# A change to a kernel

A Trainium2 kernel in Tile for eight cores. Each change is traced through the code before it is run; then its result is given, and at the end why.

## The inputs

From the reference program:

~~~python
D_MODEL = 1024
BATCH = 1
SEQ = 256
DEPTH = 2
N_MIXERS = 2
HEAD_DIM = 64
MIX_WIDTH = D_MODEL
MEM_HEADS = 4
MEM_WIDTH = MEM_HEADS * HEAD_DIM
TOK_WIDTH = MIX_WIDTH - MEM_WIDTH
MEM_LEN = 256
S5_GROUP_CH = 16
S5_GROUPS = TOK_WIDTH // S5_GROUP_CH
S5_STATE = 64
DT_MIN = 0.001
DT_MAX = 0.1
MOBA_HEADS = TOK_WIDTH // HEAD_DIM
MOBA_BLOCK = 256
MOBA_TOPK = 3
Q_CHUNK = 32
FFN_HIDDEN = -(-(8 * D_MODEL) // (3 * 256)) * 256
N_S5_LAYERS = (DEPTH + 1) // 2
N_MOBA_LAYERS = DEPTH // 2
RMS_EPS = 1e-6
NEG_INF = -1e30
kernel_name = "hybrid_s5_moba_memory_trunk"
~~~

The reference program's inputs, by name, type and shape, before any split over the cores:

~~~text
x: bfloat16 [1, 256, 1024]
mem: bfloat16 [1, 256, 1024]
mem_norm_g: bfloat16 [1024]
w_mem_kv: bfloat16 [1024, 512]
mix_norm_g: bfloat16 [2, 1024]
s5_w_in: bfloat16 [1, 1024, 1024]
s5_lambda_re: bfloat16 [1, 48, 64]
s5_lambda_im: bfloat16 [1, 48, 64]
s5_log_dt: bfloat16 [1, 48]
s5_b_re: bfloat16 [1, 48, 64, 16]
s5_b_im: bfloat16 [1, 48, 64, 16]
s5_c_re: bfloat16 [1, 48, 16, 64]
s5_c_im: bfloat16 [1, 48, 16, 64]
s5_d: bfloat16 [1, 768]
s5_w_glu: bfloat16 [1, 768, 768]
s5_b_glu: bfloat16 [1, 768]
moba_w_in: bfloat16 [1, 1024, 2560]
w_out: bfloat16 [2, 1024, 1024]
ffn_norm_g: bfloat16 [2, 1024]
w_gate: bfloat16 [2, 1024, 2816]
w_up: bfloat16 [2, 1024, 2816]
w_down: bfloat16 [2, 2816, 1024]
final_norm_g: bfloat16 [1024]
~~~

## The kernel

This version passes the check below. Parts that the changes do not touch are left out, as marked.

~~~python
import numpy as np
import concourse.bass as bass
import concourse.tile as tile
from concourse import mybir
from concourse.masks import make_identity
BF = mybir.dt.bfloat16
F16 = mybir.dt.float16
F32 = mybir.dt.float32
ALU = mybir.AluOpType
ACTF = mybir.ActivationFunctionType
AX = mybir.AxisListType
ET = mybir.EngineType
ALL = ("core_a", "core_b", "hbm")
GROUPS = [list(range(8))]
EPS = 1e-6
MAGIC = 12582912.0
TWO_PI = 6.283185307179586
HT = ((0, 128), (128, 128), (256, 96))
def input_shard_spec():
    return {
        "mem": (None, ALL, None),
        "s5_lambda_re": (None, ALL, None),
# ... lines 23 to 34 left out
        "w_up": (None, None, ALL),
        "w_down": (None, ALL, None),
    }
def _core_table():
    slopes = 2.0 ** (-8.0 * (np.arange(12) + 1) / 12)
    t = np.zeros((8, 202), np.float32)
    for c in range(8):
        h0 = c + c // 2
        t[c, 0:2] = slopes[h0:h0 + 2]
        t[c, 2 + c] = 1.0
        na = 64 if c % 2 == 0 else 32
        t[c, 10:10 + na] = 1.0
        t[c, 106 + na:202] = 1.0
    return t
def _lane_table():
    p = np.arange(128)
    tok = 4 * (p % 32) + p // 32
    t = np.zeros((128, 32 + 128 + 256), np.float32)
    t[p, p % 16] = 1.0
    t[:, 32:160] = (p[:, None] % 32) == (p[None, :] % 32)
    d = tok[:, None] - tok[None, :]
    t[:, 160:288] = 128 + d
    t[:, 288:416] = np.where(d >= 0, d, 1e30)
    return t
def kernel(tc, ins, outs):
    nc = tc.nc
    V, A, P, T, S = nc.vector, nc.scalar, nc.gpsimd, nc.tensor, nc.sync
    out = outs[0]
    core_tab = nc.inline_tensor(_core_table(), name="core_tab")
    lane_tab = nc.inline_tensor(_lane_table(), name="lane_tab")
    x = ins["x"][0]
    mem = ins["mem"][0]
    def after(dma, ins_):
        if ins_ is not None:
            tc.add_manual_dep(dma.ins, ins_.ins.name, mybir.DependencyInfo(mybir.DependencyClass.Sync, mybir.DependencyReason.DATA), reason="load pacing")
        return dma
    with (
        tc.sbuf_pool(name="wts", bufs=1) as wp,
        tc.sbuf_pool(name="act", bufs=1) as sp,
        tc.sbuf_pool(name="rot", bufs=2) as rp,
        tc.psum_pool(name="ps", bufs=1) as pp,
    ):
        def sb(shape, dt, name):
            return sp.tile(shape, dt, name=name)
        def rot(shape, dt, tag, bufs=2):
            return rp.tile(shape, dt, name=tag, tag=tag, bufs=bufs)
        def ps_mm(shape, name, dt=F32):
            return pp.tile(shape, dt, name=name, tag="mm", bufs=4)
        def ps_tp(shape, name, dt=BF):
            return pp.tile(shape, dt, name=name, tag="tp", bufs=2)
        jk = pp.tile([128, 512], F32, name="jk", tag="jk", bufs=1)
        fill = wp.tile([128, 512], BF, name="fill")
        V.memset(fill[:], 0.0)
        def busy(n):
            for _ in range(n):
                T.matmul(jk[:], fill[:, 0:128], fill[:], start=True, stop=True)
        def ps_sm(shape, name, dt=F32):
            return pp.tile(shape, dt, name=name, tag="sm", bufs=1)
        def kcols(w, start, n):
            return w.rearrange("(k p) n -> p k n", p=128)[:, :, bass.ds(start, n)]
# ... lines 95 to 102 left out
        bglu = sb([96, 1], BF, "bglu")
        gfr = sb([4, 256], BF, "gfr")
        win = wp.tile([128, 8, 160], BF, name="win")
        wkv = wp.tile([128, 8, 96], BF, name="wkv")
        wglu = wp.tile([96, 8, 96], BF, name="wglu")
        wo = [wp.tile([128, 8, 128], BF, name=f"wo{l}") for l in range(2)]
        wgu = [wp.tile([128, 8, 2, 352], BF, name=f"wgu{l}") for l in range(2)]
        wd = [wp.tile([128, 3, 1024], BF, name=f"wd{l}") for l in range(2)]
        ctab = wp.tile([128, 202], F32, name="ctab")
        lane = wp.tile([128, 416], F32, name="lane")
        wmo = wp.tile([128, 8, 416], BF, name="wmo")
        gfin = wp.tile([128, 256], F32, name="gfin")
        S.dma_start(out=xm[32:64, :], in_=mem)
        A.dma_start(out=ldt[:], in_=ins["s5_log_dt"][0].rearrange("(a b) -> b a", b=2))
        A.dma_start(out=prow[0:3, :], in_=ins["s5_lambda_re"][0].rearrange("(a b) p -> a (b p)", b=2))
        A.dma_start(out=prow[3:6, :], in_=ins["s5_lambda_im"][0].rearrange("(a b) p -> a (b p)", b=2))
        A.dma_start(out=grow[0:16, :], in_=ins["mix_norm_g"].rearrange("l (k p) -> (l k) p", p=128))
        pid = nc.sync.partition_id()
        S.dma_start(out=xm[0:32, :], in_=x.rearrange("(h c j) n -> h j c n", h=2, j=4)[bass.ds(pid // 4, 1), bass.ds(pid % 4, 1)].rearrange("a b c n -> (a b c) n"))
        warm = sb([128, 1], F32, "warm")
        V.memset(warm[:], 0.0)
        A.activation(warm[:], warm[:], ACTF.Exp)
        for ri, sfx in enumerate(("re", "im")):
            S.dma_start(out=bc[:, ri], in_=ins["s5_b_" + sfx][0].rearrange("(a b) p c -> (b p) a c", b=2))
        S.dma_start(out=grow[16:24, :], in_=ins["mem_norm_g"].rearrange("(k p) -> k p", p=128))
        S.dma_start(out=grow[24:26, :], in_=ins["ffn_norm_g"][:, :])
        for ri, sfx in enumerate(("re", "im")):
            S.dma_start(out=cc[:, ri, 0, :], in_=ins["s5_c_" + sfx][0].rearrange("g c p -> (g c) p"))
        S.dma_start(out=d_t[:], in_=ins["s5_d"][0].rearrange("(a q) -> q a", a=3))
        S.dma_start(out=win[:, :, 0:96], in_=kcols(ins["s5_w_in"][0], pid * 96, 96))
        S.dma_start(out=ctab[:], in_=core_tab[bass.ds(pid, 1), :].to_broadcast([128, 202]))
        tail = []
        def paced(dep, out_, in_):
            d = S.dma_start(out=out_, in_=in_)
            after(d, dep)
            if len(tail) >= 6:
                after(d, tail[-6])
            tail.append(d)
        def load_mem(dep):
            paced(dep, win[:, :, 96:160], kcols(ins["s5_w_in"][0], (pid // 2) * 64 + 768, 64))
            paced(dep, wkv[:, :, 0:64], kcols(ins["w_mem_kv"], (pid // 2) * 64, 64))
            paced(dep, wkv[:, :, 64:96], kcols(ins["w_mem_kv"], pid * 32 + 256, 32))
            paced(dep, bglu[:], ins["s5_b_glu"].rearrange("o n -> n o"))
            paced(dep, wglu[:], ins["s5_w_glu"][0].rearrange("(k p) n -> p k n", p=96))
            for h in range(2):
                paced(dep, xo[:, h, :], x[128 * h:128 * h + 128, bass.ds(pid * 128, 128)].rearrange("(c j) n -> j c n", j=4))
        def load_wo(dep, l):
            paced(dep, wo[l][0:96, 0:4], ins["w_out"][l, 0:384].rearrange("(k p) n -> p k n", p=96))
            paced(dep, wo[l][0:96, 4:8], ins["w_out"][l, 384:768].rearrange("(k p) n -> p k n", p=96))
            paced(dep, wo[l][96:128], ins["w_out"][l, 768:1024].rearrange("(k p) n -> p k n", p=32))
        def load_gu(dep, l, i):
            for q in range(4):
                paced(dep, wgu[l][:, 2 * q:2 * q + 2, i, :], ins[("w_gate", "w_up")[i]][l].rearrange("(k p) n -> p k n", p=128)[:, 2 * q:2 * q + 2, :])
        def load_wd(dep, l):
            for j in range(2):
                paced(dep, wd[l][:, j, :], ins["w_down"][l, 128 * j:128 * j + 128, :])
            paced(dep, wd[l][0:96, 2, :], ins["w_down"][l, 256:352, :])
        def load_tabs(dep):
            paced(dep, lane[:], lane_tab[:, :])
            paced(dep, gfr[:], ins["final_norm_g"].rearrange("(q n) -> q n", q=4))
        mw = ins["moba_w_in"][0]
        def load_mo(dep):
            for o, n, st in ((0, 128, (pid + pid // 2) * 64), (128, 128, (pid + pid // 2) * 64 + 768),
                             (256, 96, pid * 96 + 1536), (352, 64, (pid // 2) * 64 + 2304)):
                for q in range(2):
                    paced(dep, wmo[:, 4 * q:4 * q + 4, o:o + n], kcols(mw, st, n)[:, 4 * q:4 * q + 4, :])
        ident = wp.tile([128, 128], BF, name="ident")
        make_identity(nc, ident[:])
        ntab = wp.tile([128, 73], F32, name="ntab")
# ... lines 172 to 174 left out
        gm = wp.tile([128, 2], F32, name="gm")
# ... lines 176 to 178 left out
        ones1 = wp.tile([128, 1], BF, name="ones1")
        V.memset(ones1[:], 1.0)
        mhalf = wp.tile([128, 2], F32, name="mhalf")
        V.memset(mhalf[:], -0.5)
        p1 = sb([128, 2, 3, 65], BF, "p1")
        p2 = sb([128, 2, 3, 65], BF, "p2")
        V.memset(p1[:, :, :, 0:1], 0.0)
        V.memset(p2[:, :, :, 0:1], 0.0)
        cfa = [sb([128, 3, 8, 32], BF, f"cfa{ri}") for ri in range(2)]
        for ri in range(2):
            V.memset(cfa[ri][:, :, 0:3, :], 0.0)
        sel2 = wp.tile([2, 128], BF, name="sel2")
        V.tensor_copy(sel2[:].rearrange("p (b q) -> p b q", b=2), ident[0:2, 0:2].unsqueeze(2).to_broadcast([2, 2, 64]))
        sel4 = wp.tile([4, 128], BF, name="sel4")
        V.tensor_copy(sel4[:].rearrange("p (b q) -> p b q", b=4), ident[0:4, 0:4].unsqueeze(2).to_broadcast([4, 4, 32]))
        identh = wp.tile([128, 128], F16, name="identh")
        V.tensor_copy(identh[:], ident[:])
        nident = wp.tile([128, 128], F16, name="nident")
        V.tensor_scalar_mul(nident[:], ident[:], -1.0)
        identf = wp.tile([128, 128], F32, name="identf")
        V.tensor_copy(identf[:], ident[:])
        rep32 = wp.tile([32, 4, 32], BF, name="rep32")
        V.tensor_copy(rep32[:], ident[0:32, 0:32].unsqueeze(1).to_broadcast([32, 4, 32]))
        ag_h = [sb([128, 8, 256], F16, f"ag_h{i}") for i in range(2)]
        ag_y = [sb([96, 8, 128], F16, f"ag_y{h}") for h in range(2)]
        ag_m = [[sb([128, 8, 128], F16, f"ag_m{l}{h}") for h in range(2)] for l in range(2)]
        ag_x = [[sb([128, 8, 128], F16, f"ag_x{l}{h}") for h in range(2)] for l in range(3)]
        ag_s = [[sb([128, 8, 1], F32, f"ag_s{l}{h}") for h in range(2)] for l in range(3)]
        rs_0 = [sb([128, 8, 128], F16, f"rs_0{h}") for h in range(2)]
        rs_1 = [sb([128, 1024], F16, f"rs_1{h}") for h in range(2)]
        ag_o = [sb([128, 8, 256], BF, f"ag_o{h}") for h in range(2)]
        recvs = ag_h + ag_y + ag_m[0] + ag_m[1] + ag_x[0] + ag_x[1] + ag_x[2] + ag_s[0] + ag_s[1] + ag_s[2] + rs_0 + rs_1 + ag_o
        with (
            tc.collective(replica_groups=GROUPS, shared_outs=[t[:] for t in recvs], sems=len(recvs)) as cc_,
            tc.manual_schedule(engines={ET.PE, ET.Activation, ET.DVE, ET.Pool}),
        ):
            sem_of = {id(t): s for t, s in zip(recvs, cc_.sems)}
            def gather(dst, src):
                s = sem_of[id(dst)]
                inc = cc_.remote_dma_broadcast_einops(dst[:], src, remote_sem=s, repeat="R p f -> S p R f")
                cc_.wait_inc(s, inc, acquire=[dst[:]])
            def alltoall(dst, src, pat, **kw):
                s = sem_of[id(dst)]
                inc = cc_.remote_dma_broadcast_einops(dst[:], src, remote_sem=s, rearrange=pat, **kw)
                cc_.wait_inc(s, inc, acquire=[dst[:]])
            def rstd_from(ss, r):
                t = rot([128, 1], F32, "rstd_t", 4)
                V.tensor_scalar(t[:], ss, 1.0 / 1024, EPS, ALU.mult, ALU.add)
                P.tensor_tensor(r, t[:], mhalf[:, 0:1], op=ALU.pow)
            rT = ps_sm([128, 6], "rT", BF)
            dps = ps_mm([128, 3], "dps")
            T.matmul(dps[:], sel2[:], ldt[:], start=True, stop=True)
            T.transpose(rT[:], prow[:], ident[0:6, 0:6])
            dt = sb([128, 3], F32, "dt")
            A.activation(dt[:], dps[:], ACTF.Exp)
            lam = sb([128, 2, 3], F32, "lam")
            V.tensor_copy(lam[:].rearrange("p a b -> p (a b)"), rT[:])
            ld = sb([128, 2, 3], F32, "ld")
            V.tensor_tensor(ld[:], lam[:], dt[:].unsqueeze(1).to_broadcast([128, 2, 3]), op=ALU.mult)
            ssx = sb([64, 1], F32, "ssx")
            junk = sb([64, 1024], BF, "junk")
            A.activation(junk[:], xm[:], ACTF.Square, accum_out=ssx[:])
            mag = sb([128, 3, 9], F32, "mag")
            V.tensor_tensor(mag[:], ld[:, 0, :].unsqueeze(2).to_broadcast([128, 3, 9]),
                            ntab[:, 0:9].unsqueeze(1).to_broadcast([128, 3, 9]), op=ALU.mult)
            A.activation(mag[:].rearrange("p a b -> p (a b)"), mag[:].rearrange("p a b -> p (a b)"), ACTF.Exp)
            thf = sb([128, 3], F32, "thf")
            V.tensor_scalar_mul(thf[:], ld[:, 1, :], 1.0 / TWO_PI)
            f2 = lambda t: t.rearrange("p a b c -> p (a b c)")
            def phase_steps(n0, n, nm):
                ph = sb([128, 2, 3, n], F32, nm)
                phr = sb([128, 2, 3, n], F32, nm + "_r")
                return ph, [
                    lambda: V.tensor_tensor(ph[:, 1], thf[:].unsqueeze(2).to_broadcast([128, 3, n]),
                                            ntab[:, n0:n0 + n].unsqueeze(1).to_broadcast([128, 3, n]), op=ALU.mult),
                    lambda: V.tensor_scalar_add(ph[:, 0], ph[:, 1], 0.25),
                    lambda: V.tensor_scalar(f2(phr[:]), f2(ph[:]), MAGIC, MAGIC, ALU.add, ALU.subtract),
                    lambda: V.tensor_tensor(f2(ph[:]), f2(ph[:]), f2(phr[:]), op=ALU.subtract),
                ]
# ... lines 258 to 294 left out
            def make_w1p(key):
                ar, br = pairs[key]
                w1p[key] = sb([128, 3, 4, 32], F16, "w1p_" + key)
                V.tensor_tensor(
                    w1p[key][:], pw[:, ar, :, 0:4].unsqueeze(3).to_broadcast([128, 3, 4, 32]),
                    bd[:, br].unsqueeze(2).to_broadcast([128, 3, 4, 32]), op=ALU.mult)
            V.tensor_copy(cc[:, :, 1, :], cc[:, :, 0, :])
            cps = ps_tp([128, 2, 96], "cps")
            for ri in range(2):
                T.transpose(cps[:, ri], cc[:, ri].rearrange("p d q -> p (d q)"), ident[0:96, 0:96])
            dcol_ps = ps_sm([128, 3], "dcol_ps")
            T.matmul(dcol_ps[:], rep32[:].rearrange("p a b -> p (a b)"), d_t[:], start=True, stop=True)
            busy(3)
            make_w1p("rr")
            dx = V.tensor_tensor(xT[0][:], tpx[:, :, 0:32], gx[:, 0:8].unsqueeze(2).to_broadcast([128, 8, 32]), op=ALU.mult)
            load_mem(dx)
            load_wo(dx, 0)
            load_tabs(dx)
            load_gu(dx, 0, 0)
            make_w1p("ii")
            cd = sb([128, 2, 3, 32], BF, "cd")
            V.tensor_tensor(cd[:].rearrange("p r a (g c) -> p (r a) g c", g=2),
                            cps[:].rearrange("p r (a g c) -> p (r a) g c", g=2, a=3),
                            gm[:].unsqueeze(1).unsqueeze(3).to_broadcast([128, 6, 2, 16]), op=ALU.mult)
            make_w1p("ri")
            make_w1p("ir")
# ... lines 321 to 348 left out
            def make_w1(ri):
                a, b, idn = (("rr", "ii", nident), ("ri", "ir", identh))[ri]
                wps = ps_mm([128, 3, 128], f"w1ps{ri}")
                for q in range(3):
                    T.matmul(wps[:, q], w1p[a][:, q].rearrange("p j c -> p (j c)"), identh[:], start=True, stop=False)
                    T.matmul(wps[:, q], w1p[b][:, q].rearrange("p j c -> p (j c)"), idn[:], start=False, stop=True)
                A.copy(w1[ri][:].rearrange("p a n -> p (a n)"), wps[:].rearrange("p a n -> p (a n)"))
# ... lines 356 to 359 left out
            def hx(i, k, a, b):
                return ag_h[i][:, a:b, 32 * k:32 * k + 32]
            U = sb([128, 3, 2, 32], F16, "U")
# ... lines 363 to 376 left out
            def make_cw(key, eng):
                qr, cr = {"ii": (1, 1), "rr": (0, 0), "ri": (0, 1), "ir": (1, 0)}[key]
                cw[key] = sb([128, 3, 5, 32], F32, "cw_" + key)
                eng.tensor_tensor(cw[key][:], (qn if qr == cr else qneg)[:, qr].unsqueeze(3).to_broadcast([128, 3, 5, 32]),
                                  cd[:, cr].unsqueeze(2).to_broadcast([128, 3, 5, 32]), op=ALU.mult)
# ... lines 382 to 441 left out
            def emit_y(h):
# ... lines 443 to 445 left out
                for i in range(4):
                    for si, st in enumerate(steps):
                        for q in range(3):
# ... lines 449 to 452 left out
                            else:
                                wi, src, part = st
                                T.matmul(o, cfa[wi][:, q, 4 + i, :], src[:, part, q, ks],
                                         start=False, stop=(si == 5), tile_position=(0, 32 * q))
                A.activation(y_own[h][:], y[0:96, :], ACTF.Gelu)
                gather(ag_y[h], y_own[h][:])
            emit_y(0)
            emit_y(1)
            def mem_scores(qm, tag):
                s = ps_mm([128, 256], "ms_" + tag)
                for i in range(2):
                    T.matmul(s[:, 128 * i:128 * i + 128], qm, km[:, 128 * i:128 * i + 128], start=True, stop=True)
                return s
            ms0 = [mem_scores(qm0[:, 128 * h:128 * h + 128], f"l0{h}") for h in range(2)]
            busy(1)
            exp_warm = sb([96, 1], F32, "exp_warm")
            A.activation(exp_warm[:], y_own[1][:, 0:1], ACTF.Exp, scale=0.0)
            place = sb([128, 8, 128], BF, "place")
            P.tensor_tensor(place[:], ident[:].unsqueeze(1).to_broadcast([128, 8, 128]), ctab[:, 2:10].unsqueeze(2).to_broadcast([128, 8, 128]), op=ALU.mult)
            def softmax_T(s_in, nk, bias, scale, tag, ev):
                pr = rot([128, 256], F16, "pr_" + tag)
                rs = rot([128, 1], F32, "rs_" + tag)
                A.activation(pr[:, 0:nk], s_in, ACTF.Exp, bias=bias, scale=scale, accum_out=rs[:])
                V.reciprocal(rs[:], rs[:])
                V.tensor_scalar_mul(pr[:, 0:nk], pr[:, 0:nk], rs[:])
                return pr
            def flip(pr, nk, tag, ev):
                n = nk // 128
                tp = ps_tp([128, 2, 128], "tp_" + tag, F16)
                for k in range(n):
                    T.transpose(tp[:, k, :], pr[:, 128 * k:128 * k + 128], identh[:])
                pT = rot([128, 2, 128], F16, "pT_" + tag)
                (A.copy if ev is A else ev.tensor_copy)(pT[:, 0:n].rearrange("p a q -> p (a q)"), tp[:, 0:n].rearrange("p a q -> p (a q)"))
                return pT
            def row_max(s):
                nmax = rot([128, 1], F32, "mmax")
                V.reduce_max(nmax[:], s[:], axis=AX.X, negate=True)
                return nmax
            mix = [[sb([128, 128], F16, f"mix{l}{h}") for h in range(2)] for l in range(2)]
            nmax0 = [row_max(ms0[h]) for h in range(2)]
            for h in range(2):
                z = ps_mm([96, 128], f"z{h}")
                for k in range(8):
                    d = T.matmul(z[:], wglu[:, k, :], ag_y[h][:, k, :], start=(k == 0), stop=(k == 7))
                if h == 1:
                    load_gu(d, 0, 1)
                prm = softmax_T(ms0[h][:], 256, nmax0[h][:], 1.0, "m", V)
                V.tensor_scalar_mul(yh[h][:], y_own[h][:], 0.5)
                th = rot([96, 128], F32, "th")
                A.activation(th[:], z[:], ACTF.Tanh, bias=bh[:], scale=0.5)
                pT = flip(prm, 256, "m", V)
                mo = ps_mm([128, 128], f"mo{h}")
                for k in range(2):
                    T.matmul(mo[96:128, :], vm[:, k, :], pT[:, k, :], start=(k == 0), stop=(k == 1), tile_position=(0, 96))
                d = V.scalar_tensor_tensor(mix[0][h][0:96, :], th[:], 1.0, yh[h][:], ALU.add, ALU.mult)
                A.copy(mix[0][h][96:128, :], mo[96:128, :])
                gather(ag_m[0][h], mix[0][h][:])
            load_wd(d, 0)
            busy(3)
            j8 = sb([128, 8], F32, "j8")
            V.tensor_tensor_reduce(j8[:], gx[:, 8:16], ctab[:, 2:10], 1.0, 0.0, ALU.mult, ALU.add, gx[:, 26:27])
            alibi = []
            for a in range(2):
                it = sb([128, 256], F32, f"alibi{a}")
                V.tensor_scalar(it[:], lane[:, 160:416], ctab[:, a:a + 1], -8.0, ALU.mult, ALU.mult)
                alibi.append(it)
            selb = sb([128, 32], F16, "selb")
            V.tensor_copy(selb[:], lane[:, 0:32])
            gps = ps_mm([128, 256], "gps")
            T.matmul(gps[:], sel4[:], gfr[:], start=True, stop=True)
            V.tensor_copy(gfin[:], gps[:])
            hi = [[sb([128, 128], F16, f"hi{l}{h}") for h in range(2)] for l in range(3)]
            def out_proj(l, h, terms):
                acc = ps_mm([128, 128], f"x1_{l}{h}")
                for i, (lhs, rhs) in enumerate(terms):
                    T.matmul(acc[:], lhs, rhs, start=(i == 0), stop=False)
                for k in range(8):
                    T.matmul(acc[:], wo[l][:, k, :], ag_m[l][h][:, k, :], start=False, stop=(k == 7))
                return acc
            def share_a(acc, g, dst):
                snd = rot([128, 128], F16, "snd", 4)
                A.mul(snd[:], acc[:], g)
                gather(dst, snd[:])
            def share_b(acc, l, h):
                sq = rot([128, 128], BF, "sq")
                A.activation(sq[:], acc[:], ACTF.Square)
                A.copy(hi[l][h][:], acc[:])
                ssp = ps_sm([128, 1], f"ssp{l}{h}")
                T.matmul(ssp[:], sq[:], ones1[:], start=True, stop=True)
                ssc = rot([128, 1], F32, "ssc", 4)
                V.tensor_copy(ssc[:], ssp[:])
                gather(ag_s[l][h], ssc[:])
            def share_x(acc, g, dst, l, h):
                share_a(acc, g, dst)
                share_b(acc, l, h)
            def xk(src, k):
                return src[:, k, :]
            def norm_of(src):
                ss = rot([128, 1], F32, "ss", 3)
                V.tensor_reduce(ss[:], src[:].rearrange("p r o -> p (r o)"), axis=AX.X, op=ALU.add)
                r = rot([128, 1], F32, "rcol", 3)
                rstd_from(ss[:], r[:])
                return r
            first = {}
            def gate_mm(l, h, src):
                gt = ps_mm([128, 352], f"gt{l}{h}")
                for k in range(8):
                    d = T.matmul(gt[:], xk(src, k), wgu[l][:, k, 0, :], start=(k == 0), stop=(k == 7))
                    if k == 0:
                        first[f"gt{l}{h}"] = d
                return gt
            def gate_up(l, h, src, ssrc, gt=None):
                gt = gate_mm(l, h, src) if gt is None else gt
                ups_ = []
                for o, n in ((0, 256), (256, 96)):
                    up = ps_mm([128, 256], f"up{l}{h}{o}")
                    for k in range(8):
                        T.matmul(up[:, 0:n], xk(src, k), wgu[l][:, k, 1, o:o + n], start=(k == 0), stop=(k == 7))
                    ups_.append(up)
                def fin():
                    r = norm_of(ssrc)
                    r2 = rot([128, 2], F32, "r2", 3)
                    V.tensor_scalar_mul(r2[:, 0:1], r[:], 0.5)
                    V.tensor_tensor(r2[:, 1:2], r2[:, 0:1], r[:], op=ALU.mult)
                    th = rot([128, 352], F32, "thg")
                    A.activation(th[:], gt[:], ACTF.Tanh, scale=r2[:, 0:1])
                    ga = rot([128, 352], F32, "ga")
                    hid = rot([128, 352], F16, "hid")
                    V.scalar_tensor_tensor(ga[:], th[:], 1.0, gt[:], ALU.add, ALU.mult)
                    for up, o, n in ((ups_[0], 0, 256), (ups_[1], 256, 96)):
                        V.scalar_tensor_tensor(hid[:, o:o + n], up[:, 0:n], r2[:, 1:2], ga[:, o:o + n], ALU.mult, ALU.mult)
                    return hid
                return fin
            def hid_T(hid):
                hT = rot([128, 3, 128], F16, "hT")
                tp = ps_tp([128, 2, 128], "tp_hid", F16)
                for j in range(2):
                    T.transpose(tp[:, j, :], hid[:, 128 * j:128 * j + 128], identh[:])
                A.copy(hT[:, 0:2].rearrange("p a q -> p (a q)"), tp[:].rearrange("p a q -> p (a q)"))
                tp2 = ps_tp([96, 128], "tp_hid2", F16)
                T.transpose(tp2[:], hid[:, 256:352], identh[:])
                V.tensor_copy(hT[0:96, 2], tp2[:])
                return hT
            def down(l, h, hT, extra=None):
                part = rot([128, 1024], F16, "part")
                for c in range(4):
                    dn = ps_mm([128, 256], f"do{l}{h}{c}")
                    for j, (o, n) in enumerate(HT):
                        first[f"do{l}{h}"] = T.matmul(dn[:], hT[0:n, j], wd[l][0:n, j, 256 * c:256 * c + 256], start=(j == 0), stop=(j == 2 and extra is None))
                    if extra is not None:
                        T.matmul(dn[:], extra, place[:, 2 * c:2 * c + 2].rearrange("p a q -> p (a q)"), start=False, stop=True)
                    if c % 2 == 0:
                        A.copy(part[:, 256 * c:256 * c + 256], dn[:])
                    else:
                        d = V.tensor_copy(part[:, 256 * c:256 * c + 256], dn[:])
                return part, d
            for h in range(2):
                share_x(out_proj(0, h, [(xo[:, h, :], ident[:])]), gx[:, 24:25], ag_x[0][h], 0, h)
            def send_0(h, hid):
                part, _ = down(0, h, hid_T(hid))
                alltoall(rs_0[h], part[:].rearrange("p (r f) -> p r f", r=8), "R p S f -> S p R f")
            def sum_0(h):
                acc = ps_mm([128, 128], f"x2_{h}")
                T.matmul(acc[:], identh[:], hi[0][h][:], start=True, stop=False)
                for k in range(8):
                    T.matmul(acc[:], rs_0[h][:, k, :], identh[:], start=False, stop=(k == 7))
                return acc
            def share_2(h, acc):
                share_x(acc, gx[:, 26:27], ag_x[1][h], 1, h)
            busy(3)
            fin = gate_up(0, 0, ag_x[0][0], ag_s[0][0])
            gt1 = gate_mm(0, 1, ag_x[0][1])
            load_mo(first["gt00"])
            send_0(0, fin())
            fin = gate_up(0, 1, ag_x[0][1], ag_s[0][1], gt1)
            hid = fin()
            acc = sum_0(0)
            share_2(0, acc)
            send_0(1, hid)
            load_wo(first["do01"], 1)
            load_gu(first["do01"], 1, 0)
            busy(3)
            qkT = [sb([128, 2, 128], F16, f"qkT{h}") for h in range(2)]
            va = [sb([128, 2, 96], F16, f"va{h}") for h in range(2)]
            def att_proj(h, mid=None, mid2=None):
                src = ag_x[1][h]
                pj = ps_mm([128, 416], f"pj{h}")
# ... lines 640 to 650 left out
                if mid is not None:
                    mid2(acc)
                tqk = ps_tp([128, 2, 128], f"tqk{h}", F16)
                T.transpose(tqk[:, 0], qk[:, 0:128], identh[:])
                T.transpose(tqk[:, 1], qk[:, 128:256], identh[:])
                tqm = ps_sm([64, 128], f"tqm{h}")
                T.transpose(tqm[:], qm[:], identf[:])
                V.tensor_copy(qkT[h][:], tqk[:])
                qmT = rot([64, 128], F32, "qmT")
                A.mul(qmT[:], tqm[:], 0.125)
                V.scalar_tensor_tensor(va[h][:], pj[:, 256:352].unsqueeze(1).to_broadcast([128, 2, 96]), r[:],
                                       ctab[:, 10:202].rearrange("p (a n) -> p a n", a=2), ALU.mult, ALU.mult)
                if mid is not None:
                    share_b(acc, 1, 1)
                return qmT
            def att_scores(h, qmT):
                s_ = [ps_mm([128, 256], f"s{h}{a}") for a in range(2)]
                for i in range(h + 1):
                    for a in range(2):
                        first[f"s{h}"] = T.matmul(s_[a][:, 128 * i:128 * i + 128], qkT[h][64 * a:64 * a + 64, 0], qkT[i][64 * a:64 * a + 64, 1], start=True, stop=True)
                return s_, mem_scores(qmT[:], f"l1{h}")
            def att_soft(h, s_, sm, mid=None):
                nk = 128 * (h + 1)
                den = rot([128, 3], F32, "den3")
                prs = []
                for a in range(2):
                    sbs = rot([128, 256], F32, "sbs")
                    mn = rot([128, 1], F32, "mn")
                    pr = rot([128, 256], F16, f"pr_h{a}")
                    V.tensor_tensor_reduce(sbs[:, 0:nk], s_[a][:, 0:nk], alibi[a][:, 256 - nk:256], -0.125, 3e38, ALU.add, ALU.min, mn[:])
                    A.activation(pr[:, 0:nk], sbs[:, 0:nk], ACTF.Exp, bias=mn[:], scale=-1.0, accum_out=den[:, a:a + 1])
                    prs.append(pr)
                    if a == 0 and mid is not None:
                        mid()
# ... lines 685 to 691 left out
                V.reciprocal(den[:, 2:3], den[:, 2:3])
                V.tensor_scalar_mul(prm[:], prm[:], den[:, 2:3])
                return prs, prm
            def att_out(h, prs, prm):
                n = h + 1
                tp = ps_tp([128, 2, n, 128], f"tph{h}", F16)
                for a in range(2):
                    for i in range(n):
                        T.transpose(tp[:, a, i], prs[a][:, 128 * i:128 * i + 128], identh[:])
                pT = rot([128, 2, n, 128], F16, f"pTh{h}", 1)
                A.copy(pT[:].rearrange("p a i q -> p (a i q)"), tp[:].rearrange("p a i q -> p (a i q)"))
                tpm = ps_tp([128, 2, 128], f"tpm{h}", F16)
                for i in range(2):
                    T.transpose(tpm[:, i], prm[:, 128 * i:128 * i + 128], identh[:])
                pTm = rot([128, 2, 128], F16, "pT_m")
                V.tensor_copy(pTm[:], tpm[:])
                ao = ps_mm([128, 128], f"ao{h}")
                for a in range(2):
                    for i in range(n):
                        T.matmul(ao[0:96, :], va[i][:, a, :], pT[:, a, i], start=(a + i == 0), stop=(a == 1 and i == h))
                for k in range(2):
                    T.matmul(ao[96:128, :], vm[:, k, :], pTm[:, k, :], start=(k == 0), stop=(k == 1), tile_position=(0, 96))
                V.tensor_copy(mix[1][h][:], ao[:])
                gather(ag_m[1][h], mix[1][h][:])
            def share_1(h):
                share_x(out_proj(1, h, [(identh[:], hi[1][h][:])]), gx[:, 25:26], ag_x[2][h], 2, h)
            qmT0 = att_proj(0, lambda: sum_0(1), lambda acc: share_a(acc, gx[:, 26:27], ag_x[1][1]))
            sc0 = att_scores(0, qmT0)
            load_gu(first["s0"], 1, 1)
            busy(3)
            pr0 = att_soft(0, *sc0)
            att_out(0, *pr0)
            busy(1)
            qmT1 = att_proj(1)
            sc1 = att_scores(1, qmT1)
            load_wd(first["s1"], 1)
            acc = out_proj(1, 0, [(identh[:], hi[1][0][:])])
            busy(2)
            pr1 = att_soft(1, *sc1, mid=lambda: share_a(acc, gx[:, 25:26], ag_x[2][0]))
            share_b(acc, 2, 0)
            att_out(1, *pr1)
            busy(1)
            def last_a(h, hid):
                part, _ = down(1, h, hid_T(hid), hi[2][h][:])
                alltoall(rs_1[h], part[:], "R (S a) f -> S (R a) f", sizes={"a": 16})
            def last_b(h):
                x3 = ps_mm([128, 256], f"x3_{h}")
                for q in range(4):
                    T.matmul(x3[32 * q:32 * q + 32, :], selb[:], rs_1[h][:, 256 * q:256 * q + 256], start=True, stop=True, tile_position=(0, 32 * q))
                sq = rot([128, 256], BF, "sq3")
                s3 = rot([128, 1], F32, "s3")
                A.activation(sq[:], x3[:], ACTF.Square, accum_out=s3[:])
                xg = rot([128, 256], F32, "xg")
                V.tensor_tensor(xg[:], x3[:], gfin[:], op=ALU.mult)
                tot = ps_sm([128, 1], f"tot{h}")
                T.matmul(tot[:], lane[:, 32:160], s3[:], start=True, stop=True)
                r = rot([128, 1], F32, "rfin")
                rstd_from(tot[:], r[:])
                fo = rot([128, 256], BF, "fo")
                V.tensor_scalar_mul(fo[:], xg[:], r[:])
                gather(ag_o[h], fo[:])
                for q in range(4):
                    dst = out[0, 128 * h:128 * h + 128, 256 * q:256 * q + 256].rearrange("(r a j) f -> a j r f", r=2, j=4)
                    (S if q % 2 or h == 0 else A).dma_start(out=dst, in_=ag_o[h][32 * q:32 * q + 16].rearrange("a (j r) f -> a j r f", j=4))
            fin = gate_up(1, 0, ag_x[2][0], ag_s[2][0])
            hid = fin()
            share_1(1)
            last_a(0, hid)
            busy(2)
            fin = gate_up(1, 1, ag_x[2][1], ag_s[2][1])
            hid = fin()
            last_a(1, hid)
            last_b(0)
            busy(8)
            last_b(1)
~~~

## The check

Each version is built for the chip and then run in the instruction-level simulator with its race detector on. The run must end, and the outputs must be finite and agree with the reference within bounds. A version can fail by a data race, a semaphore race, a deadlock, NaN or inf, wrong values, a read of memory that it has not written, or a refusal by the build. The simulator fills memory that was never written with NaN and refuses most reads of bytes that still belong to an earlier tile. Tile gives a tile its slot at its first write; tiles of one tag take their slots in the order in which the code first writes them, while other ready work may be reordered; a deadlock over slots is found when the kernel is built.

## Change 1, to the kernel above

~~~diff
--- before.py
+++ after.py
@@ -49,9 +49,10 @@
 def _lane_table():
     p = np.arange(128)
     tok = 4 * (p % 32) + p // 32
-    t = np.zeros((128, 32 + 128 + 256), np.float32)
+    t = np.zeros((128, 64 + 96 + 256), np.float32)
     t[p, p % 16] = 1.0
-    t[:, 32:160] = (p[:, None] % 32) == (p[None, :] % 32)
+    t[p, 48 + p % 16] = 1.0
+    t[:, 64:128] = (p[:, None] % 16) == (p[None, :64] % 16)
     d = tok[:, None] - tok[None, :]
     t[:, 160:288] = 128 + d
     t[:, 288:416] = np.where(d >= 0, d, 1e30)
@@ -111,7 +112,7 @@
         ctab = wp.tile([128, 202], F32, name="ctab")
         lane = wp.tile([128, 416], F32, name="lane")
         wmo = wp.tile([128, 8, 416], BF, name="wmo")
-        gfin = wp.tile([128, 256], F32, name="gfin")
+        gfin = wp.tile([64, 256], F32, name="gfin")
         S.dma_start(out=xm[32:64, :], in_=mem)
         A.dma_start(out=ldt[:], in_=ins["s5_log_dt"][0].rearrange("(a b) -> b a", b=2))
         A.dma_start(out=prow[0:3, :], in_=ins["s5_lambda_re"][0].rearrange("(a b) p -> a (b p)", b=2))
@@ -189,8 +190,8 @@
             V.memset(cfa[ri][:, :, 0:3, :], 0.0)
         sel2 = wp.tile([2, 128], BF, name="sel2")
         V.tensor_copy(sel2[:].rearrange("p (b q) -> p b q", b=2), ident[0:2, 0:2].unsqueeze(2).to_broadcast([2, 2, 64]))
-        sel4 = wp.tile([4, 128], BF, name="sel4")
-        V.tensor_copy(sel4[:].rearrange("p (b q) -> p b q", b=4), ident[0:4, 0:4].unsqueeze(2).to_broadcast([4, 4, 32]))
+        sel4 = wp.tile([4, 64], BF, name="sel4")
+        V.tensor_copy(sel4[:].rearrange("p (b q) -> p b q", b=4), ident[0:4, 0:4].unsqueeze(2).to_broadcast([4, 4, 16]))
         identh = wp.tile([128, 128], F16, name="identh")
         V.tensor_copy(identh[:], ident[:])
         nident = wp.tile([128, 128], F16, name="nident")
@@ -206,7 +207,7 @@
         ag_s = [[sb([128, 8, 1], F32, f"ag_s{l}{h}") for h in range(2)] for l in range(3)]
         rs_0 = [sb([128, 8, 128], F16, f"rs_0{h}") for h in range(2)]
         rs_1 = [sb([128, 1024], F16, f"rs_1{h}") for h in range(2)]
-        ag_o = [sb([128, 8, 256], BF, f"ag_o{h}") for h in range(2)]
+        ag_o = [sb([64, 8, 256], BF, f"ag_o{h}") for h in range(2)]
         recvs = ag_h + ag_y + ag_m[0] + ag_m[1] + ag_x[0] + ag_x[1] + ag_x[2] + ag_s[0] + ag_s[1] + ag_s[2] + rs_0 + rs_1 + ag_o
         with (
             tc.collective(replica_groups=GROUPS, shared_outs=[t[:] for t in recvs], sems=len(recvs)) as cc_,
@@ -233,6 +234,8 @@
             A.activation(dt[:], dps[:], ACTF.Exp)
             lam = sb([128, 2, 3], F32, "lam")
             V.tensor_copy(lam[:].rearrange("p a b -> p (a b)"), rT[:])
+            for q in range(2):
+                P.dma_start(out=wgu[0][:, 4 * q:4 * q + 4, 0, :], in_=ins["w_gate"][0].rearrange("(k p) n -> p k n", p=128)[:, 4 * q:4 * q + 4, :])
             ld = sb([128, 2, 3], F32, "ld")
             V.tensor_tensor(ld[:], lam[:], dt[:].unsqueeze(1).to_broadcast([128, 2, 3]), op=ALU.mult)
             ssx = sb([64, 1], F32, "ssx")
@@ -310,7 +313,8 @@
             load_mem(dx)
             load_wo(dx, 0)
             load_tabs(dx)
-            load_gu(dx, 0, 0)
+            load_gu(dx, 0, 1)
+            load_wd(dx, 0)
             make_w1p("ii")
             cd = sb([128, 2, 3, 32], BF, "cd")
             V.tensor_tensor(cd[:].rearrange("p r a (g c) -> p (r a) g c", g=2),
@@ -469,13 +473,6 @@
             A.activation(exp_warm[:], y_own[1][:, 0:1], ACTF.Exp, scale=0.0)
             place = sb([128, 8, 128], BF, "place")
             P.tensor_tensor(place[:], ident[:].unsqueeze(1).to_broadcast([128, 8, 128]), ctab[:, 2:10].unsqueeze(2).to_broadcast([128, 8, 128]), op=ALU.mult)
-            def softmax_T(s_in, nk, bias, scale, tag, ev):
-                pr = rot([128, 256], F16, "pr_" + tag)
-                rs = rot([128, 1], F32, "rs_" + tag)
-                A.activation(pr[:, 0:nk], s_in, ACTF.Exp, bias=bias, scale=scale, accum_out=rs[:])
-                V.reciprocal(rs[:], rs[:])
-                V.tensor_scalar_mul(pr[:, 0:nk], pr[:, 0:nk], rs[:])
-                return pr
             def flip(pr, nk, tag, ev):
                 n = nk // 128
                 tp = ps_tp([128, 2, 128], "tp_" + tag, F16)
@@ -490,13 +487,18 @@
                 return nmax
             mix = [[sb([128, 128], F16, f"mix{l}{h}") for h in range(2)] for l in range(2)]
             nmax0 = [row_max(ms0[h]) for h in range(2)]
+            prm0, rs0 = [], []
+            for h in range(2):
+                prm0.append(rot([128, 256], F16, "pr_m"))
+                rs0.append(rot([128, 1], F32, "rs_m"))
+                A.activation(prm0[h][:], ms0[h][:], ACTF.Exp, bias=nmax0[h][:], accum_out=rs0[h][:])
             for h in range(2):
                 z = ps_mm([96, 128], f"z{h}")
                 for k in range(8):
                     d = T.matmul(z[:], wglu[:, k, :], ag_y[h][:, k, :], start=(k == 0), stop=(k == 7))
-                if h == 1:
-                    load_gu(d, 0, 1)
-                prm = softmax_T(ms0[h][:], 256, nmax0[h][:], 1.0, "m", V)
+                prm = prm0[h]
+                V.reciprocal(rs0[h][:], rs0[h][:])
+                V.tensor_scalar_mul(prm[:], prm[:], rs0[h][:])
                 V.tensor_scalar_mul(yh[h][:], y_own[h][:], 0.5)
                 th = rot([96, 128], F32, "th")
                 A.activation(th[:], z[:], ACTF.Tanh, bias=bh[:], scale=0.5)
@@ -507,8 +509,7 @@
                 d = V.scalar_tensor_tensor(mix[0][h][0:96, :], th[:], 1.0, yh[h][:], ALU.add, ALU.mult)
                 A.copy(mix[0][h][96:128, :], mo[96:128, :])
                 gather(ag_m[0][h], mix[0][h][:])
-            load_wd(d, 0)
-            busy(3)
+            busy(1)
             j8 = sb([128, 8], F32, "j8")
             V.tensor_tensor_reduce(j8[:], gx[:, 8:16], ctab[:, 2:10], 1.0, 0.0, ALU.mult, ALU.add, gx[:, 26:27])
             alibi = []
@@ -516,11 +517,8 @@
                 it = sb([128, 256], F32, f"alibi{a}")
                 V.tensor_scalar(it[:], lane[:, 160:416], ctab[:, a:a + 1], -8.0, ALU.mult, ALU.mult)
                 alibi.append(it)
-            selb = sb([128, 32], F16, "selb")
-            V.tensor_copy(selb[:], lane[:, 0:32])
-            gps = ps_mm([128, 256], "gps")
-            T.matmul(gps[:], sel4[:], gfr[:], start=True, stop=True)
-            V.tensor_copy(gfin[:], gps[:])
+            selb = sb([128, 64], F16, "selb")
+            V.tensor_copy(selb[:], lane[:, 0:64])
             hi = [[sb([128, 128], F16, f"hi{l}{h}") for h in range(2)] for l in range(3)]
             def out_proj(l, h, terms):
                 acc = ps_mm([128, 128], f"x1_{l}{h}")
@@ -538,6 +536,7 @@
                 A.activation(sq[:], acc[:], ACTF.Square)
                 A.copy(hi[l][h][:], acc[:])
                 ssp = ps_sm([128, 1], f"ssp{l}{h}")
+                busy(3)
                 T.matmul(ssp[:], sq[:], ones1[:], start=True, stop=True)
                 ssc = rot([128, 1], F32, "ssc", 4)
                 V.tensor_copy(ssc[:], ssp[:])
@@ -592,6 +591,7 @@
                 tp2 = ps_tp([96, 128], "tp_hid2", F16)
                 T.transpose(tp2[:], hid[:, 256:352], identh[:])
                 V.tensor_copy(hT[0:96, 2], tp2[:])
+                busy(2)
                 return hT
             def down(l, h, hT, extra=None):
                 part = rot([128, 1024], F16, "part")
@@ -613,12 +613,16 @@
                 alltoall(rs_0[h], part[:].rearrange("p (r f) -> p r f", r=8), "R p S f -> S p R f")
             def sum_0(h):
                 acc = ps_mm([128, 128], f"x2_{h}")
+                busy(2)
                 T.matmul(acc[:], identh[:], hi[0][h][:], start=True, stop=False)
                 for k in range(8):
                     T.matmul(acc[:], rs_0[h][:, k, :], identh[:], start=False, stop=(k == 7))
                 return acc
             def share_2(h, acc):
                 share_x(acc, gx[:, 26:27], ag_x[1][h], 1, h)
+            gps = ps_mm([64, 256], "gps")
+            T.matmul(gps[:], sel4[:], gfr[:], start=True, stop=True)
+            V.tensor_copy(gfin[:], gps[:])
             busy(3)
             fin = gate_up(0, 0, ag_x[0][0], ag_s[0][0])
             gt1 = gate_mm(0, 1, ag_x[0][1])
@@ -664,6 +668,7 @@
                     share_b(acc, 1, 1)
                 return qmT
             def att_scores(h, qmT):
+                busy(1)
                 s_ = [ps_mm([128, 256], f"s{h}{a}") for a in range(2)]
                 for i in range(h + 1):
                     for a in range(2):
@@ -705,6 +710,7 @@
                     T.transpose(tpm[:, i], prm[:, 128 * i:128 * i + 128], identh[:])
                 pTm = rot([128, 2, 128], F16, "pT_m")
                 V.tensor_copy(pTm[:], tpm[:])
+                busy(2)
                 ao = ps_mm([128, 128], f"ao{h}")
                 for a in range(2):
                     for i in range(n):
@@ -735,24 +741,30 @@
                 part, _ = down(1, h, hid_T(hid), hi[2][h][:])
                 alltoall(rs_1[h], part[:], "R (S a) f -> S (R a) f", sizes={"a": 16})
             def last_b(h):
-                x3 = ps_mm([128, 256], f"x3_{h}")
-                for q in range(4):
-                    T.matmul(x3[32 * q:32 * q + 32, :], selb[:], rs_1[h][:, 256 * q:256 * q + 256], start=True, stop=True, tile_position=(0, 32 * q))
-                sq = rot([128, 256], BF, "sq3")
-                s3 = rot([128, 1], F32, "s3")
+                x3 = ps_mm([64, 256], f"x3_{h}")
+                for b in range(2):
+                    for q in range(2):
+                        c = 2 * q + b
+                        T.matmul(x3[32 * q:32 * q + 32, :], selb[:, 32 * b:32 * b + 32], rs_1[h][:, 256 * c:256 * c + 256],
+                                 start=(b == 0), stop=(b == 1), tile_position=(0, 32 * q))
+                sq = rot([64, 256], BF, "sq3")
+                s3 = rot([64, 1], F32, "s3")
                 A.activation(sq[:], x3[:], ACTF.Square, accum_out=s3[:])
-                xg = rot([128, 256], F32, "xg")
+                xg = rot([64, 256], F32, "xg")
                 V.tensor_tensor(xg[:], x3[:], gfin[:], op=ALU.mult)
-                tot = ps_sm([128, 1], f"tot{h}")
-                T.matmul(tot[:], lane[:, 32:160], s3[:], start=True, stop=True)
-                r = rot([128, 1], F32, "rfin")
-                rstd_from(tot[:], r[:])
-                fo = rot([128, 256], BF, "fo")
+                tot = ps_sm([64, 1], f"tot{h}")
+                T.matmul(tot[:], lane[0:64, 64:128], s3[:], start=True, stop=True)
+                t = rot([64, 1], F32, "tfin")
+                r = rot([64, 1], F32, "rfin")
+                V.tensor_scalar(t[:], tot[:], 1.0 / 1024, EPS, ALU.mult, ALU.add)
+                P.tensor_tensor(r[:], t[:], mhalf[0:64, 0:1], op=ALU.pow)
+                fo = rot([64, 256], BF, "fo")
                 V.tensor_scalar_mul(fo[:], xg[:], r[:])
                 gather(ag_o[h], fo[:])
-                for q in range(4):
-                    dst = out[0, 128 * h:128 * h + 128, 256 * q:256 * q + 256].rearrange("(r a j) f -> a j r f", r=2, j=4)
-                    (S if q % 2 or h == 0 else A).dma_start(out=dst, in_=ag_o[h][32 * q:32 * q + 16].rearrange("a (j r) f -> a j r f", j=4))
+                for i in range(2):
+                    dst = out[0, 128 * h + 64 * i:128 * h + 64 * i + 64, :].rearrange("(a j) (q f) -> q a j f", j=4, q=4)
+                    src = ag_o[h][:].rearrange("p (j r) f -> p j r f", r=2)[:, :, i, :].rearrange("(q a) j f -> q a j f", q=4)
+                    (A if i and h else S).dma_start(out=dst, in_=src)
             fin = gate_up(1, 0, ag_x[2][0], ag_s[2][0])
             hid = fin()
             share_1(1)
~~~

### Trace

1. The diff, hunk by hunk.
   - `_lane_table`: columns 0:64 become two selectors, 64:128 a mod-16 equality, 128:160 zero.
   - `gfin` becomes [64, 256], `sel4` [4, 64], `ag_o` [64, 8, 256].
   - Two Pool DMAs load `wgu[0][:, :, 0, :]`. `load_gu(dx, 0, 1)` and `load_wd(dx, 0)` move forward.
   - `softmax_T` is removed. Both exps go ahead of the z loop (tags `pr_m`, `rs_m`).
   - `selb` becomes [128, 64], and `gps` moves behind the layer-0 `share_x` calls.
   - `busy` calls are added or shortened (bank `jk`).
   - `last_b` works on 64 partitions, with new tag `tfin` and two output DMAs per half.

2. Lane table. Width is 64+96+256 = 416, equal to `lane`'s width. `p[None, :64]` is (1, 64), so the equality is (128, 64) and fills 64:128. The alibi slice 160:416 is unchanged. The printed readers are `lane[:, 0:64]`, `lane[0:64, 64:128]` and `lane[:, 160:416]`, all written by `lane_tab` through `load_tabs`. No printed line reads the old 32:160.

3. Gate weights. Is any part of `wgu[0]` now unloaded? Pool q=0 writes k 0..3 and q=1 writes k 4..7 of index 0. `load_gu(dx, 0, 1)` writes index 1 in four pairs of k. All 8x2x352 columns are written, and the two loaders touch disjoint bytes. The first reader is `gate_mm(0, 0, ...)`, ordered by Tile's tracked dependency. Source and destination were already paired in an HWDGE load, so no cast is introduced. Each Pool DMA has 128x4 runs of 704 bytes, about 32 per engine, which is small.

4. `load_wd(dx, 0)`. `wd[0]` has no earlier reader or writer, so an early write has nothing to overwrite. `paced` waits on `tail[-6]`, a DMA issued earlier on the same path, so no cycle forms. The later callers still use `first["gt00"]`, `first["do01"]`, `first["s0"]` and `first["s1"]`. `d` is no longer needed after the z loop.

5. Exps. Can the two live `prm0` tiles block? `pr_m` and `rs_m` have bufs=2 and exactly two are written. Scalar order is exp_warm, Exp(h=0), Exp(h=1), Tanh. Each Exp waits for `ms0[h]` and `row_max`, both issued before. The `mm` order is ms0, ms1, z0, mo0, z1, mo1. z1 takes ms0's slot after its Exp, which is now earlier, and mo1 takes ms1's. No wait points forward. Scale was 1.0 in the removed call, and the omitted scale gives the same value. Each half then runs its reciprocal and multiply before `flip`. A later `pr_m` writer may be in the omitted part of `att_soft`; nothing is assumed of it.

6. `gps`. Its `mm` slot follows x1_00 and x1_01 and is freed by `V.tensor_copy(gfin[:], gps[:])`. Then gt00, two ups and gt01 need four slots. x1_00 and x1_01 are freed by `share_a` and `share_b`, traced earlier on Scalar. `fin()` of half 0 needs only the first three of these tiles, so it does not wait on a later slot. `sel4[:]` [4, 64] against `gfr` [4, 256] gives [64, 256], and partition 16c+m holds `gfr[c]`.

7. `busy` calls. Each writes `jk`, a tag of one buffer in its own bank, with only TensorE accesses. In `share_b` and `sum_0` it stands between a `tile()` call and the first write, but `jk` is another tag, so the order inside `sm` and `mm` stays. The TensorE stream gets longer but gains no new operand to wait for.

8. `last_b` matmuls. `rs_1` partition is 16R+a. `selb[:, 0:32]` has ones at p%16 in local columns 0..15. `selb[:, 32:64]` comes from lane 48..63, local columns 16..31.
   - b=0, q=0: chunk 0, rows 0..31, start; rows 16..31 get zeros.
   - b=0, q=1: chunk 2, rows 32..63, start.
   - b=1, q=0: chunk 1 added, real values at rows 16..31.
   - b=1, q=1: chunk 3 added, real values at rows 48..63.

   So row 16c+a holds chunk c. Does the second start erase the first's written-bits? The Trainium skill's PSUM page says a first matmul clears bits over the bank on the quadrants it writes, and groups in different quadrants are independent. q=0 and q=1 are quadrants 0 and 1, so both sums survive.

9. Norm. `tot` contracts 64 partitions of `s3` with (p%16 == j%16), adding four chunks per token: 1024 channels, matching 1.0/1024. `tfin`, `mhalf[0:64, 0:1]` and `rfin` all have 64 partitions starting at 0. Pool reads SBUF only; `tot` in PSUM is read by Vector. `xg`, which reads `x3` from PSUM and `gfin` from SBUF, has one PSUM input. `fo` fits `ag_o` [64, 8, 256] in `gather`.

10. Output indices. Core S = 2j+r holds half-partition 16S+a, which is token 4*(16r+a)+j = 64r+4a+j. The destination for i starts at 64i and names (a j), so token 64i+4a+j. The source takes R = 2j+i and partition 16q+a. At q=0, a=0, j=0, i=1: R=1, token 64. At q=3, a=15, j=3, i=1: partition 63, R=7, token 127, channels 768:1024. Every element is written once.

11. The legality of that source. `"(q a) j f -> q a j f"` leaves dim 0 stepping 16 partitions and dim 1 stepping one partition. The Trainium skill's DMA page warns that an SBUF-side pattern whose non-leading dim steps whole partitions builds and runs but mis-addresses on the chip: later steps stay inside the partition's row. Does it bite here? Taken literally, a=1 would lie one 4096-byte row past `ag_o` in the same partition. The destination's q step of 256 and a step of 4096 elements keep the two dims from being merged on that side. However, the SBUF page describes the flat indexing of an access pattern as moving to another partition, and the DMA page says such a pattern builds. Under flat indexing, which a simulator over access patterns would use, partition 16q+a is read and the values are those of step 10. Which reading the simulated check uses cannot be settled from the printed lines, so this stays a real but unproven risk.

12. Weighing. Slots, written-bits, weight loads, token order and norm scale all close. The riskiest new access is the split-partition source of the final DMA; under flat indexing it is closed by `[:, :, i, :].rearrange("(q a) j f -> q a j f", q=4)` matching `dst`. If it is read as the chip does, bytes outside `ag_o` would reach the output. No fault is certain on every reading, so the forecast is a pass with that reservation.

Verdict before the run: it passes the check (chance of passing: 66 in 100).

### Result

The version read memory that it had not written, or went out of bounds.

~~~text
concourse.bass_interp.WorkerFailure: Worker process crashed during simulation: 1 (exit code 1), 2 (exit code 1), 5 (exit code 1), 7 (exit code 1), 8 (exit code 1)
Worker 1 raised ValueError: ag_o0_213: access pattern [[32768, 4], [512, 64], [1, 256]] at element offset 0, with 2-byte elements, spans bytes [0, 65024) of each partition, counted from the tensor's first byte there, but the tensor's bytes there are [0, 4096). On trn2 a run past the end does not wrap into the next partition: it lands on whatever is allocated after the tensor in the same one. Keep the access inside the tensor, or allocate one tensor that covers the whole range
(The other workers' errors are in this exception's `raised`, and on stderr.)
~~~

## Trying a fix

Step 11 already found this. The message's [32768, 4] is `q` stepping 16 rows of 2048 elements; [512, 64] merges `a` with `j`, so later steps cross partitions. They end at element 63*512+256 = 32512, byte 65024, against 4096 held by `ag_o0`.

~~~diff
--- before.py
+++ after.py
@@ -762,8 +762,7 @@
                 V.tensor_scalar_mul(fo[:], xg[:], r[:])
                 gather(ag_o[h], fo[:])
-                for i in range(2):
-                    dst = out[0, 128 * h + 64 * i:128 * h + 64 * i + 64, :].rearrange("(a j) (q f) -> q a j f", j=4, q=4)
-                    src = ag_o[h][:].rearrange("p (j r) f -> p j r f", r=2)[:, :, i, :].rearrange("(q a) j f -> q a j f", q=4)
-                    (A if i and h else S).dma_start(out=dst, in_=src)
+                for q in range(4):
+                    dst = out[0, 128 * h:128 * h + 128, 256 * q:256 * q + 256].rearrange("(r a j) f -> a j r f", r=2, j=4)
+                    (S if q % 2 or h == 0 else A).dma_start(out=dst, in_=ag_o[h][16 * q:16 * q + 16].rearrange("a (j r) f -> a j r f", j=4))
             fin = gate_up(1, 0, ag_x[2][0], ag_s[2][0])
             hid = fin()
~~~

Each DMA now takes 16 partitions from dim 0, and `j`, `r`, `f` stay within the 2048-element row. Partition 16q+a and R=2j+r reach token 64r+4a+j and channels from 256q, so four DMAs cover each half once. The form matches the passing kernel with its start moved from 32q to 16q. The compact tiles remain. A race or wrong value that the early stop hid is the main risk, judged small because the printed slots, sums and indices close. Chance of passing: 88 in 100.

The patched version passed the check.

The patched version passed, so the run confirms that slicing `ag_o[h]` per `q` keeps the final stores in bounds and the values right; it was not run on a chip. The patch cures the fault and adds no ordering. It gives up the change's two stores per half for four, while the 64-partition tiles stay. The printed code shows no second place to mend.

## Why change 1 failed

The deciding rule is in the message and the Trainium skill's DMA page: partitions come from dim 0 alone, and later steps run on in the same partition. The page measured this on trn2 for DMA sources, so on a chip other SBUF bytes would reach `out`. Before the change, `ag_o[h][32 * q:32 * q + 16]`, one DMA per `q`, kept the partitions in dim 0.

The trace in hindsight. Step 11 went wrong after reaching the right lines. It worked out that "a=1 would lie one 4096-byte row past `ag_o` in the same partition", then wrote that the reading used "cannot be settled" and leaned on flat indexing. It cited the SBUF page for that reading, but the page names it in order to reject it. The printed shape [64, 8, 256] and the `"(q a) j f -> q a j f"` split were enough to show the overrun.

Step 10's source partition 16q+a holds only as logical indexing; its "Every element is written once" does not show that the source bytes are addressable. Its token and channel arithmetic was sound, and the patched version keeps that layout. Step 12 then called no fault certain, though this access overruns on every schedule. No step noticed that the old store avoided the split by slicing the 16 partitions per `q`.

To carry over. For any SBUF-side access pattern, and above all where DMAs over partition slices are merged into one through a rearrange, write out its steps and counts: only dim 0 may step partitions, and the later dims, counted from the start offset, must stay inside one partition's row of the tensor. The DMA page exempts only a destination walked through a DGE shape register.
